# A change to a kernel

A Trainium2 kernel in raw Bass. Each change is traced through the code before it is run; then its result is given, and at the end why.

## The inputs

From the reference program:

~~~python
D_MODEL = 2048
BATCH = 1
SEQ = 256
DEPTH = 1
CHUNK = 64
EPS = 1e-6
N_MOD = 9
D_FF = 5632
SSD_D_INNER = 2048
SSD_HEAD_DIM = 64
SSD_HEADS = SSD_D_INNER // SSD_HEAD_DIM
SSD_GROUPS = 8
SSD_STATE = 128
SSD_CONV = 4
SSD_XBC = SSD_D_INNER + 2 * SSD_GROUPS * SSD_STATE
ATT_HEADS = 16
ATT_KV_HEADS = 4
ATT_HEAD_DIM = 128
ATT_WIDTH = ATT_HEADS * ATT_HEAD_DIM
ATT_KV_WIDTH = ATT_KV_HEADS * ATT_HEAD_DIM
IDX_HEADS = 16
IDX_HEAD_DIM = 64
TOPK_MAX = 256
Q_BLOCK = 128
ALIBI_MAX_BIAS = 8.0
N_BRANCH = 2
IN_SPLITS = (SSD_D_INNER, SSD_XBC, SSD_HEADS, ATT_WIDTH, ATT_KV_WIDTH, ATT_KV_WIDTH,
             IDX_HEADS * IDX_HEAD_DIM, IDX_HEAD_DIM, IDX_HEADS, N_BRANCH * D_MODEL)
D_IN_PROJ = sum(IN_SPLITS)
kernel_name = 'hybrid_ssd_dsa_macaron_block'
~~~

The reference program's inputs, by name, type and shape:

~~~text
x: float32 [1, 256, 2048]
c: float32 [1, 2048]
positions: int32 [1, 256]
w_ada: float32 [1, 2048, 18432]
b_ada: float32 [1, 18432]
norm_ffn1: float32 [1, 2048]
ffn1_w1: float32 [1, 2048, 5632]
ffn1_w3: float32 [1, 2048, 5632]
ffn1_w2: float32 [1, 5632, 2048]
norm_mix: float32 [1, 2048]
w_in: float32 [1, 2048, 14448]
ssd_conv_w: float32 [1, 4, 4096]
ssd_conv_b: float32 [1, 4096]
ssd_dt_bias: float32 [1, 32]
ssd_a_log: float32 [1, 32]
ssd_d: float32 [1, 32]
ssd_norm: float32 [1, 2048]
q_norm: float32 [1, 128]
k_norm: float32 [1, 128]
w_br_ssd: float32 [1, 2048, 2048]
w_br_att: float32 [1, 2048, 2048]
w_out: float32 [1, 2048, 2048]
norm_ffn2: float32 [1, 2048]
ffn2_w1: float32 [1, 2048, 5632]
ffn2_w3: float32 [1, 2048, 5632]
ffn2_w2: float32 [1, 5632, 2048]
~~~

## The kernel

This version passes the check below. Parts that the changes do not touch are left out, as marked.

~~~python
from contextlib import ExitStack
import numpy as np
import concourse.bass as bass
from concourse import mybir
F32 = mybir.dt.float32
F32R = mybir.dt.float32r
I32 = mybir.dt.int32
ALU = mybir.AluOpType
ACT = mybir.ActivationFunctionType
AX = mybir.AxisListType
P = 128
T = 256
HALF = T // P
D = 2048
KT = D // P
FF = 5632
NB = 512
FBLK = FF // NB
QB = D // NB
UNIT = 2 * NB
UPB = KT // 2
RAW = 4
SPLIT = 4
LAG = 3
EPS = 1e-6
CHUNK = 64
# ... lines 27 to 36 stand in the diff
ADA_MIXED = 3
ADA_MERGE = ADA_MIX + ADA_MIXED
ADA_FFN2 = ADA_MERGE + QB - 1
SSD_H = 32
# ... lines 41 to 61 left out
class At:
    def __init__(self, n0, per=0, trip=0):
        self.n0, self.per, self.trip = n0, per, trip
    def __add__(self, k):
        return At(self.n0 + k, self.per, self.trip)
    def slot(self, ring):
        assert self.per % ring == 0
        return self.n0 % ring
    def count(self, each=1, plus=0):
        n = self.n0 // each + plus
        if self.per == 0:
            return n
        assert self.per % each == 0
        return self.trip * (self.per // each) + n
def build(nc, x, c, positions, w_ada, b_ada, norm_ffn1, ffn1_w1, ffn1_w3, ffn1_w2, norm_mix, w_in,
# ... lines 77 to 79 left out
    base = [0]
# ... lines 81 to 83 left out
    def region(size):
        at = base[0]
        base[0] += (size + 31) // 32 * 32
        return at
    KB = 1024
# ... lines 89 to 91 left out
    xT_hi = place("xT_hi", region(KT * T * 4), [KT, T], F32R)
    xT_lo = place("xT_lo", region(KT * T * 4), [KT, T], F32R)
    xT_raw = place("xT_raw", base[0] - KT * T * 4, [KT, T])
# ... lines 95 to 100 left out
    badaT = place("badaT", region(144 * 4), [144])
    modT = place("modT", region(144 * 4), [144])
    cact = place("cact", region(KT * 4), [KT])
    ident = place("ident", region(P * 4), [P])
    upper = place("upper", region(P * 4), [P])
    ones = place("ones", region(P * 4), [P])
    scale_col = place("scale_col", region(KT * 4), [KT])
# ... lines 108 to 133 left out
    h_base = place("h_base", region(32), [8])
    h_rstd = place("h_rstd", region(32), [8])
    top8 = place("top8", region(HALF * 32), [HALF, 8])
# ... lines 137 to 143 stand in the diff
    silu_a = place("silu_a", at_temp + 20 * KB, [HALF, NB])
    act_tok = place("act_tok", at_temp + 24 * KB, [HALF, NB])
    aT_hi = place("aT_hi", at_temp + 28 * KB, [4, T], F32R)
    aT_lo = place("aT_lo", at_temp + 32 * KB, [4, T], F32R)
    norm_tmp = place("norm_tmp", at_temp + 20 * KB, [2, 2, T])
# ... lines 149 to 195 left out
    psum = ctx.enter_context(nc.psum_tensor("psum", [P, 8, NB], F32))
    def sem(name):
        return ctx.enter_context(nc.semaphore(name))
    raw_in = [sem(f"raw_in{k}") for k in range(RAW)]
    hi_ready = sem("hi_ready")
    split_ready = sem("split_ready")
# ... lines 202 to 207 stand in the diff
    c_in = sem("c_in")
    c_turned = sem("c_turned")
    c_ready = sem("c_ready")
    x_in = sem("x_in")
    consts = sem("consts")
    rows_turned = sem("rows_turned")
    cols_ready = sem("cols_ready")
    cact_ready = sem("cact_ready")
    squares = sem("squares")
    sums_ready = sem("sums_ready")
    staged = sem("staged")
# ... lines 219 to 223 left out
    scale_ready = sem("scale_ready")
    xn_turned = sem("xn_turned")
    xm_ready = sem("xm_ready")
    xhi_ready = sem("xhi_ready")
    xlo_ready = sem("xlo_ready")
# ... lines 229 to 328 left out
    Y_ADDS = [0, (FBLK + QB) * QB]
    Y_MIX = FBLK * QB
    ffn_w = [(ffn1_w1[0], ffn1_w3[0], ffn1_w2[0]), (ffn2_w1[0], ffn2_w3[0], ffn2_w2[0])]
    ffn_norm_col = [16, 48]
# ... lines 333 to 340 stand in the diff
    BODY = 2 * BLOCK
    mod_cols = lambda chunk: slice(chunk * KT, (chunk + 1) * KT)
    def rows_cols(w, row, cols):
        return w[row:row + 2 * P, cols].rearrange("(k p) n -> p k n", p=P)
    def span(start, size):
        return slice(start, start + size) if isinstance(start, int) else bass.ds(start, size)
    def ffn_sources(f, first, i):
        w1, w3, w2 = ffn_w[f]
        if first:
            cols = (slice(0, NB), slice(0, NB), slice(NB, 2 * NB))
            return [rows_cols((w1, w3, w1)[w], 2 * P * j, cols[w]) for w, j in FIRST_ORDER]
        w2_rows = w2[span(i * NB, NB), :]
        cols = span((i + 1) * NB, NB)
# ... lines 354 to 364 left out
    def merge_sources(b, trip):
        sl = (lambda base: slice(base, base + NB)) if b == 0 else (lambda base: bass.ds(trip * NB + (base + NB), NB))
        parts = block_sources(w_in[0], sl(G0)) + block_sources(w_in[0], sl(G0 + D))
        if b:
            parts += ffn_w2_sources(w_out[0][bass.ds(trip * NB, NB), :])
        return parts + block_sources(w_br_ssd[0], sl(0)) + block_sources(w_br_att[0], sl(0))
    def ada_source(e, k):
        return w_ada[0][k * P:(k + 1) * P, span(e * ADA_COLS, ADA_COLS)]
# ... lines 373 to 379 stand in the diff
        landed = deep + (merge - first) // ADA_RING
        if m.n0 < ffn2:
            return 2 + m.n0 % 2, (m + -merge).count(each=2, plus=landed + 1), m.count(plus=-1)
# ... lines 383 to 392 stand in the diff
        elif where == "trip":
            at = [6 + 2 * i for i in range(KT)]
        else:
            at = [1 + 2 * i for i in range(KT)]
        return at.index(w) if w in at else None
    def mixed_ada(n):
# ... lines 399 to 401 left out
        at = [1 + 27 * k // 16 for k in range(KT)]
# ... lines 403 to 411 left out
    def _(sp):
        def load_unit(n, source):
            s = n.slot(RAW)
            if n.n0 >= RAW:
                sp.wait_ge(split_ready, n.count(plus=1 - RAW))
            sp.dma_start(as2(raw[:, s, :]), source).then_inc(raw_in[s], 16)
        def load_ada(m, source):
            slot, _, free = ada_slot(m)
# ... lines 420 to 439 stand in the diff
                    e, k = divmod(i, KT)
                    e += (ADA_FIRST, ADA_FFN2)[f]
                    if f and i == 0:
                        sp.wait_ge(unit_done, n)
# ... lines 444 to 456 left out
            for n in range(MIX, M0):
                if n in FRONT_UNITS:
# ... lines 459 to 461 left out
                    sp.wait_ge(split_ready, n + 1 - RAW)
# ... lines 463 to 473 left out
            sp.wait_ge(logits_ready, HEADS)
# ... lines 475 to 482 left out
        for q in range(QB):
            cols = slice(q * NB, (q + 1) * NB)
            sp.wait_ge(h_ready, 2 * QB + q + 1)
            sp.dma_start(out[0].rearrange("(s p) d -> p s d", p=P)[:, :, cols], h[:, :, cols]).then_inc(stored, 16)
        sp.wait_ge(stored, 16 * QB)
    @block.gpsimd
    def _(pool):
        nc.gpsimd.memset(ident[:], 0.0).then_inc(consts, 1)
        nc.gpsimd.memset(upper[:], 1.0).then_inc(consts, 1)
        nc.gpsimd.memset(ones[:], 1.0).then_inc(consts, 1)
# ... lines 493 to 499 left out
        def inverse_root(dst, mid, src, size, signal):
            nc.gpsimd.tensor_scalar(mid, src, 1.0 / size, EPS, ALU.mult, ALU.add).then_inc(mean_ready, 1)
# ... lines 502 to 504 left out
        def norm(f):
            pool.wait_ge(sums_ready, f + 1)
            inverse_root(rstd[:], rbase[:], row_sums[:], D, rstd_ready)
            if f == 0:
                return
            pool.wait_ge(row_copied, f)
            rows = rstd_row[:].rearrange("p (o t) -> p o t", o=1).broadcast_to((P, 2, T))
            for j in range(UPB):
                pool.wait_ge(staged, UPB * f + j + 1)
                if j >= 2:
                    pool.wait_ge(xlo_ready, UPB * f + j - 1)
                nc.gpsimd.tensor_tensor(norm_tmp[:, j % 2], xT_raw[:, 2 * j:2 * j + 2, :], rows, ALU.mult).then_inc(xm_ready, 1)
# ... lines 517 to 544 left out
    def _(act):
# ... lines 546 to 550 left out
        nc.scalar.activation(cact[:], vecT[:, 0:KT], ACT.Silu).then_inc(cact_ready, 1)
        row = 0
        for v, count in ((c, 16), (norm_ffn1, 16), (norm_mix, 16), (norm_ffn2, 16), (ssd_norm, 16),
                         (ssd_conv_b, 32), (q_norm, 1), (k_norm, 1)):
# ... lines 555 to 567 left out
        def cast_units(upto):
            while done[0] < upto:
                cast(At(done[0]))
                done[0] += 1
        def cast(n):
            act.wait_ge(raw_in[n.slot(RAW)], n.count(each=RAW, plus=1) * 16)
            if n.n0 >= SPLIT:
                act.wait_ge(unit_done, n.count(plus=1 - SPLIT))
# ... lines 576 to 579 left out
            nc.scalar.activation(w_hi[:, n.slot(SPLIT), 0:size], raw[:, n.slot(RAW), 0:size], ACT.Copy).then_inc(hi_ready, 1)
        act.wait_ge(pos_in, 16 * 5)
        nc.scalar.activation(a_exp[:], a_exp[:], ACT.Exp).then_inc(a_exp_ready, 1)
        def square(f, q):
            cols = slice(q * NB, (q + 1) * NB)
# ... lines 585 to 588 left out
        def stage(f, j):
            act.wait_ge(xn_turned, UPB * f + j + 1)
            bank = turn_bank(f, j)
# ... lines 592 to 597 left out
            ins.then_inc(staged, 1)
        def norm_first():
            act.wait_ge(x_in, 16)
            for q in range(QB):
                square(0, q)
            act.wait_ge(rstd_ready, 1)
            for half in range(HALF):
                nc.scalar.activation(y[:, half, :], h[:, half, :], ACT.Copy, scale=rstd[:, half:half + 1]).then_inc(xn_ready, 1)
            for j in range(UPB):
                stage(0, j)
            cast_units(SPLIT)
        def turn_tail(f, n):
            for q in range(QB):
                cast_units(n + 2 * q + 5)
                act.wait_ge(h_ready, (f - 1) * QB + q + 1)
                square(f, q)
# ... lines 614 to 620 stand in the diff
        def gate_copy(k):
# ... lines 622 to 627 stand in the diff
            for j in range(UPB):
                act.wait_ge(xm_ready, UPB * f + j + 1)
                if f == 0:
                    ins = nc.scalar.activation(xT_hi[:, 2 * j:2 * j + 2, :], norm_tmp[:, j % 2], ACT.Copy)
                else:
                    for k in range(2):
                        col = mod_cols((0, 3, 6)[f]).start + 2 * j + k
                        ins = nc.scalar.activation(xT_hi[:, 2 * j + k, :], norm_tmp[:, j % 2, k, :], ACT.Identity,
                                                   bias=modT[:, col:col + 1])
# ... lines 637 to 646 stand in the diff
                ins = nc.scalar.activation(silu_a[:, s, :], psum[:, bank + s, :], ACT.Silu)
            ins.then_inc(silu_ready, 1)
        def act_hi(o, bank=4):
            act.wait_ge(act_turned, o.count(plus=1))
# ... lines 651 to 653 left out
        def ffn(f):
            n0 = ffn_base[f]
            o0 = f * FBLK
# ... lines 657 to 659 left out
            def second(n, o):
                for u in range(SECOND):
                    cast_units(n.n0 + u + 1)
                    if u == 4:
                        act.wait_ge(unit_done, n.n0)
                        silu(o + 1, FIRST_BANK[2])
                    if u == 7:
                        act_hi(o, 0)
            def hidden(n, o):
                for u in range(BLOCK):
                    if n.per:
                        cast(n + u)
                    else:
                        cast_units(n.n0 + u + 1)
                    if u == 7:
                        act_hi(o)
                    if u == UPB - 1 + LAG:
                        act.wait_ge(unit_done, (n + UPB).count())
                        silu(o + 1)
# ... lines 679 to 710 left out
        def conv_silu(b):
# ... lines 712 to 714 left out
            first = 0 if kind[b] == "xs" else 4 * i
            nc.scalar.activation(dst[:, first:first + 4, :], conv[:], ACT.Silu).then_inc(conv_out, 1)
# ... lines 717 to 907 left out
    def _(dve):
        done = [0]
        def sub(n):
            dve.wait_ge(hi_ready, n.count(plus=1))
            size = FRONT_KT * FRONT_COLS if n.per == 0 and n.n0 in FRONT_UNITS else UNIT
            nc.vector.tensor_tensor(w_lo[:, n.slot(SPLIT), 0:size], raw[:, n.slot(RAW), 0:size],
                                    w_hi[:, n.slot(SPLIT), 0:size], ALU.subtract).then_inc(split_ready, 1)
        def sub_units(upto):
            while done[0] < upto:
                sub(At(done[0]))
                done[0] += 1
# ... lines 919 to 922 left out
        def ada_add(m, k):
            slot, landed, _ = ada_slot(m)
            e = At(m.n0 // KT, m.per // KT, m.trip)
            acc, two = ada_acc_of(e)
            dve.wait_ge(ada_in[slot], landed * 16)
            src = ada_row(slot)
            if k == 0:
                if e.n0 >= (2 if two else 1):
                    dve.wait_ge(ada_summed, e.count(plus=-1 if two else 0))
                nc.vector.tensor_scalar(acc[:], src, cact[:, 0:1], None, ALU.mult).then_inc(ada_used, 1)
            else:
# ... lines 934 to 944 stand in the diff
            dve.wait_ge(rows_turned, 1)
            nc.vector.tensor_copy(vecT[:, KT:114], psum[:, 0, KT:114])
            nc.vector.tensor_copy(convT[:], psum[:, 0, 128:256])
            nc.vector.tensor_copy(badaT[:], psum[:, 0, 256:400]).then_inc(cols_ready, 1)
        def position_rows():
            dve.wait_ge(pos_in, 16 * 5)
            dve.wait_ge(cols_ready, 1)
            nc.vector.tensor_scalar(q_scale[:], vecT[:, 112:113], float(HD ** -0.5), None, ALU.mult).then_inc(q_scale_ready, 1)
            nc.vector.tensor_copy(key_pos[:], pos_row[:])
            nc.vector.tensor_copy(query_pos[:], pos_col[:]).then_inc(pos_ready, 1)
            dve.wait_ge(pos_ready, 1)
            nc.vector.tensor_scalar(pos_row[:], pos_row[:], 6, None, ALU.arith_shift_right)
            nc.vector.tensor_scalar(pos_col[:], pos_col[:], 6, None, ALU.arith_shift_right).then_inc(pos_ready, 1)
            dve.wait_ge(pos_ready, 2)
            nc.vector.tensor_copy(key_chunk[:], pos_row[:])
            nc.vector.tensor_copy(query_chunk[:], pos_col[:]).then_inc(pos_ready, 1)
        def sum_squares(f):
# ... lines 962 to 987 stand in the diff
                e, k = divmod(peeled[f], KT)
                e += (ADA_FIRST, ADA_FFN2)[f]
                ada_add(At(e * KT + k), k)
                peeled[f] += 1
        mixed = [MIX]
        def ada_mixed():
            while mixed[0] < done[0]:
                if mixed_ada(mixed[0]):
                    e, k = mixed_ada(mixed[0])
                    ada_add(At(e * KT + k), k)
                mixed[0] += 1
        def scale_out(f, mods, part=slice(0, KT)):
            dve.wait_ge(mod_ready, mods)
# ... lines 1001 to 1058 stand in the diff
            if o.n0:
                dve.wait_ge(act_turned, o.count())
            for s in range(HALF):
                ins = nc.vector.tensor_tensor(act_tok[:, s, :], silu_a[:, s, :], psum[:, bank + s, :], ALU.mult)
            ins.then_inc(prod_ready, 1)
        def act_lo(o, bank=4):
            dve.wait_ge(ahi_ready, o.count(plus=1))
# ... lines 1066 to 1070 left out
        def y_add(o, q, n, banks=(6, 4, 6, 4)):
            bank = banks[q]
            dve.wait_ge(unit_done, n.count())
            if o.n0 in (0, Y_MIX, Y_ADDS[1]) or o.per:
                dve.wait_ge(y_zero, 1 if o.n0 < Y_MIX else 2 if o.n0 < Y_ADDS[1] else 3)
# ... lines 1076 to 1081 left out
        def ffn(f):
            n0 = ffn_base[f]
            o0 = f * FBLK
# ... lines 1085 to 1087 left out
            def second(n, o, adds):
                for u in range(SECOND):
                    sub_units(n.n0 + u + 1)
                    ada_peeled(f)
                    if u == 2:
                        prod(o, n)
                    if u == 7:
                        act_lo(o, 0)
                    if u == 10:
                        prod(o + 1, n + UPB, 4)
                    if u in (12, 14):
                        q = (u - 12) // 2
                        y_add(adds + q, q, n + (UPB + 2 * q + 2), SECOND_BANKS)
            def hidden(n, o, adds, w0=0, ada=None, after_second=False):
                for u in range(BLOCK):
                    if n.per:
                        sub(n + u)
                        k = ada_unit_after("trip", w0 + u)
                        if ada and k is not None:
                            ada_add(At(ada.n0 * KT + k, KT, ada.trip), k)
                    else:
                        sub_units(n.n0 + u + 1)
                        ada_peeled(f)
                    if after_second and u in (0, 2):
                        q = 2 + u // 2
                        y_add(At(Y_ADDS[f] + q), q, n + (2 * q + 2 - UPB), SECOND_BANKS)
                    if u == 2 and not after_second:
                        prod(o, n)
                    if u == 7:
                        act_lo(o)
                    if u in (12, 14, 16, 18):
# ... lines 1119 to 1127 stand in the diff
                    hidden(At(n0 + PEELED + e * BLOCK, BODY, trip), At(o0 + 2 + e, 2, trip),
                           At(Y_ADDS[f] + (2 + e) * QB, 2 * QB, trip), e * BLOCK, piece if f == 0 else None)
                if f == 0:
                    mod_out(piece, 6)
# ... lines 1132 to 1139 left out
        def finish(n, adds, k, factor):
            for q in range(QB):
                sub_units(n.n0 + min(2 * q + 4, UPB))
                cols = slice(q * NB, (q + 1) * NB)
# ... lines 1144 to 1151 left out
                dve.wait_ge(y_added, adds + min(q + 1, QB - 1))
                nc.vector.scalar_tensor_tensor(out=y[:, :, cols], in0=gate, scalar=factor, in1=y[:, :, cols],
                                               op0=ALU.mult, op1=ALU.mult).then_inc(gated, 1)
# ... lines 1155 to 1160 left out
                bank = 4
                dve.wait_ge(unit_done, (n + (2 * q + 2)).count())
                dve.wait_ge(gated, steps_before + 2)
                nc.vector.scalar_tensor_tensor(out=y[:, :, cols], in0=gate, scalar=factor, in1=psum[:, bank:bank + HALF, :],
                                               op0=ALU.mult, op1=ALU.mult).then_inc(y_added, 1)
                dve.wait_ge(y_added, adds + q + 1)
                nc.vector.tensor_tensor(h[:, :, cols], h[:, :, cols], y[:, :, cols], ALU.add).then_inc(h_ready, 1)
        def pair(b):
            return 2 * (b % 2)
        def conv_tap(b, j):
# ... lines 1171 to 1174 left out
            for k in range(4):
                if j:
                    dve.wait_ge(taps, 12 * b + 4 * (j - 1) + k + 1)
                col = 32 * j + channel + k
                nc.vector.scalar_tensor_tensor(out=conv[:, k, :], in0=padded[:, b % 2, k, j:j + T],
                                               scalar=convT[:, col:col + 1], in1=conv[:, k, :],
                                               op0=ALU.mult, op1=ALU.add).then_inc(taps, 1)
# ... lines 1182 to 1191 left out
        def dt_rest(part):
# ... lines 1193 to 1210 left out
            nc.vector.scalar_tensor_tensor(out=dta[:], in0=dt[:], scalar=-1.0,
                                           in1=a_exp[:].rearrange("p (o n) -> p o n", o=1).broadcast_to((P, HALF, SSD_H)),
                                           op0=ALU.mult, op1=ALU.mult).then_inc(dta_ready, 1)
        def cum_out():
# ... lines 1215 to 1217 left out
            nc.vector.tensor_tensor(acum[:, 2, :], psum[:, 4, 64:96], acum[:, 0, :], ALU.add).then_inc(acum_ready, 1)
# ... lines 1219 to 1354 left out
        def merge_att(n, b):
            dve.wait_ge(unit_done, n.count())
            dve.wait_ge(pair_read[1], (b + NW // 2 + 1).count() if not b.per else At(NW // 2 + 1 + 2 * b.n0, 2, b.trip).count())
# ... lines 1358 to 1360 left out
            dve.wait_ge(pair_read[1], At(NW // 2 + 2 + 2 * b.n0, 2 if b.per else 0, b.trip).count())
            dve.wait_ge(pair_read[0], At(NW // 2 + 2 + 2 * b.n0, 2 if b.per else 0, b.trip).count())
            nc.vector.tensor_tensor(sg0[:], sg0[:], sg1[:], ALU.add).then_inc(merged, 1)
        def merged_lo(b):
            dve.wait_ge(m_hi, b.count(plus=1))
# ... lines 1366 to 1369 left out
        def mixer():
# ... lines 1371 to 1441 left out
            done[0] = MEND
            sub_units(MEND + LAG)
            merge_att(At(MEND), At(QB - 1))
# ... lines 1445 to 1451 stand in the diff
        norm(2)
        ffn(1)
    @block.tensor
    def _(pe):
        def turn(dst, src, rows_=P):
            return nc.tensor.transpose(dst, src, ident[0:rows_, 0:rows_])
        def unit(n, hi, lo, kt, bank, first, last):
            pe.wait_ge(split_ready, n.count(plus=1))
            s = n.slot(SPLIT)
            for half in range(HALF):
                toks = slice(half * P, (half + 1) * P)
                for k in range(2):
                    whi, wlo = w_hi[:, s, k * NB:(k + 1) * NB], w_lo[:, s, k * NB:(k + 1) * NB]
                    o = psum[:, bank + half, :]
                    a, b = first and k == 0, last and k == 1
                    nc.tensor.matmul(o, hi[:, kt + k, toks], whi, start=a, stop=False)
# ... lines 1468 to 1476 stand in the diff
            pe.wait_ge(prod_ready, o.count(plus=1))
            for k in range(4):
                for half in range(HALF):
# ... lines 1480 to 1488 stand in the diff
        turn(psum[:, 0, 256:384], badas[:, 0, :])
        turn(psum[:, 0, 384:400], badas[0:16, 1, :], 16).then_inc(rows_turned, 1)
        def turn_x(f, j, src):
            bank = turn_bank(f, j)
            for k in range(2):
                for half in range(HALF):
                    ins = turn(psum[:, bank, k * T + half * P:k * T + (half + 1) * P],
# ... lines 1496 to 1511 stand in the diff
                pe.wait_ge(staged, UPB * f + j - 1)
            turn_x(f, j, h)
        def turn_tail(f, u):
# ... lines 1515 to 1524 left out
        def ffn(f):
            n0 = ffn_base[f]
            o0 = f * FBLK
# ... lines 1528 to 1540 stand in the diff
                    unit(n + u, xT_hi, xT_lo, 2 * u, 4, u == 0, u == UPB - 1)
                for q in range(QB):
                    if q == 0:
                        pe.wait_ge(alo_ready, o.count(plus=1))
# ... lines 1545 to 1552 stand in the diff
                        unit(n + (UPB + 2 * q + k), aT_hi, aT_lo, 2 * k, SECOND_BANKS[q], k == 0, k == 1)
            def hidden(n, o, adds, mods=None, ada=None, after_second=False):
                pe.wait_ge(silu_ready, o.count(plus=1))
                if after_second:
                    pe.wait_ge(y_added, (adds + -2).count())
                for u in range(UPB):
                    if u == 5:
                        if adds.n0:
                            pe.wait_ge(y_added, adds.count())
                        turn_act(o)
                    unit(n + u, xT_hi, xT_lo, 2 * u, 0, u == 0, u == UPB - 1)
                for q in range(QB):
                    bank = 6 if q % 2 == 0 else 4
                    if q == 0:
                        pe.wait_ge(alo_ready, o.count(plus=1))
                        pe.wait_ge(mod_ready, mods.count())
                    if q >= 2:
                        pe.wait_ge(y_added, (adds + (q - 1)).count())
                    for k in range(2):
                        unit(n + (UPB + 2 * q + k), aT_hi, aT_lo, 2 * k, bank, k == 0, k == 1)
# ... lines 1573 to 1585 stand in the diff
                    hidden(At(n0 + PEELED + e * BLOCK, BODY, trip), At(o0 + 2 + e, 2, trip),
                           At(Y_ADDS[f] + (2 + e) * QB, 2 * QB, trip), piece, piece if f == 0 and e == 1 else None)
            n = At(n0 + FFN_UNITS - UPB)
            pe.wait_ge(silu_ready, o0 + FBLK)
            pe.wait_ge(mod_ready, (ADA_MIX, N_ADA)[f])
            turn_gate((2, 8)[f])
            turn_act(At(o0 + FBLK - 1))
            pe.wait_ge(alo_ready, o0 + FBLK)
            for q in range(QB):
                if q >= 2:
                    pe.wait_ge(y_added, Y_ADDS[f] + (FBLK - 1) * QB + q - 1)
                bank = 6 if q % 2 == 0 else 4
# ... lines 1598 to 1603 left out
        def fm_unit(n, kt, bank, first, last):
            pe.wait_ge(split_ready, n + 1)
            s = n % SPLIT
            for j in range(4):
                o = psum[:, bank + j // 2, (j % 2) * T:(j % 2 + 1) * T]
                for k in range(2):
                    cols = slice(k * NB + j * P, k * NB + (j + 1) * P)
# ... lines 1611 to 1626 left out
        def turn_gate(chunk):
            turn(psum[0:KT, 0, 0:P], modT[:, mod_cols(chunk)]).then_inc(gate_turned, 1)
        def plain(o, a, b, first=True, last=True):
# ... lines 1630 to 1639 left out
        def cumulate():
# ... lines 1641 to 1644 left out
            plain(psum[:, 4, 64:96], ones[:], dta[:, 0, :]).then_inc(cum_ready, 1)
# ... lines 1646 to 1663 left out
        def ssd_y(g):
# ... lines 1665 to 1667 left out
            if g == 2:
                pe.wait_ge(mod_ready, ADA_MERGE)
# ... lines 1670 to 1682 left out
        def index(j):
            if j == 0:
                qb = at_block["qi"] + 1
                pe.wait_ge(pair_read[(qb - 1) % 2], (qb - 1) // 2 + 1)
                pe.wait_ge(pair_read[qb % 2], qb // 2 + 1)
                pe.wait_ge(kiT_ready, 1)
            else:
                pe.wait_ge(rel_ready, j)
            pe.wait_ge(seg_ready, 6 if j < 4 else 7)
            for half in range(HALF):
                for e in range(2):
                    rows = slice(64 * e, 64 * e + 64)
                    ins = plain(psum[:, 5 + e, half * T:(half + 1) * T], qiT[rows, j, half * P:(half + 1) * P], kiT[rows, :])
            ins.then_inc(index_done, 1)
# ... lines 1697 to 1737 left out
        def turn_merged(b, adds=None):
# ... lines 1739 to 1748 left out
        def out_quarter(n, q, adds, tail=False):
            if q >= 2:
                pe.wait_ge(y_added, (adds + (q - 1)).count())
            bank = 6 if q % 2 == 0 else 4
# ... lines 1753 to 1758 left out
        def mixer():
# ... lines 1760 to 1802 left out
            for n in range(M0, M1):
# ... lines 1804 to 1807 left out
                part, u = divmod(n - M0, UPB)
# ... lines 1809 to 1836 left out
        def merge_unit(n, part, u, reads):
# ... lines 1838 to 1843 left out
            hi, lo = ((xT_hi, xT_lo), (xT_hi, xT_lo), (yT_hi, yT_lo), (oT_hi, oT_lo))[part]
# ... lines 1845 to 1884 left out
~~~

## The check

Each version is built for the chip and then run in the instruction-level simulator with its race detector on. The run must end, and the outputs must be finite and agree with the reference within bounds. A version can fail by a data race, a semaphore race, a deadlock, NaN or inf, wrong values, a read of memory that it has not written, or a refusal by the build. The simulator fills memory that was never written with NaN and refuses most reads of bytes that still belong to an earlier tile. The race detector takes semaphore waits and drains, with what follows from them, as order. Queue order serves between TensorE's matmuls and transposes, except in the row-tile case below; on another engine it does not order a compute instruction's write after an earlier compute instruction's read, whatever the distance. It also counts as data races, when nothing orders them, two engines on one PSUM bank and 32-partition quadrant, reads included; two matmuls from different row tiles of one tiling mode into one bank and quadrant; and two Pool instructions in which different Q7 cores both read or both write the same 16 partitions, the cores being counted from each operand's start partition. A wait on an engine's compute instruction covers its earlier compute instructions. Most reads of SBUF or PSUM bytes last written under another tensor's name are refused, padding included.

## Change 1, to the kernel above

~~~diff
--- before.py
+++ after.py
@@ -27,10 +27,11 @@
 N_MOD = 9
 ADA_COLS = 1024
 ADA_RING = 4
-ADA_DEEP = 12
+ADA_DEEP = 8
 N_ADA = N_MOD * D // ADA_COLS
 ADA_FIRST = 4
-ADA_ORDER = (0, 2, 1, 3)
+ADA_SHARE = (1, 6, 11, 17, 22, 27, 33, 38, 43, 49, 54, 60)
+N_SHARE = len(ADA_SHARE)
 ADA_PEELED = 2
 TRIPS = (FBLK - 3) // 2
 ADA_MIX = ADA_FIRST + ADA_PEELED + TRIPS
@@ -137,7 +138,7 @@
     row_max = place("row_max", region(16), [2, HALF])
     row_sum = place("row_sum", region(16), [2, HALF])
     row_inv = place("row_inv", region(16), [2, HALF])
-    at_temp = base[0]
+    at_temp = (base[0] + P - 1) // P * P
     ada_raw = place("ada_raw", at_temp, [ADA_RING, ADA_COLS])
     ada_more = place("ada_more", at_temp + 52 * KB, [ADA_DEEP - ADA_RING, ADA_COLS])
     ada_acc = [place("ada_acc0", at_temp + 16 * KB, [ADA_COLS]), place("ada_acc1", at_temp + 40 * KB, [ADA_COLS])]
@@ -202,6 +203,7 @@
     unit_done = sem("unit_done")
     ada_in = [sem(f"ada_in{k}") for k in range(ADA_DEEP)]
     ada_used = sem("ada_used")
+    ada_taken = sem("ada_taken")
     ada_summed = sem("ada_summed")
     mod_ready = sem("mod_ready")
     rows_in = sem("rows_in")
@@ -333,8 +335,12 @@
     FIRST = 3 * UPB
     FIRST_ORDER = [(w, j) for j in range(UPB) for w in range(3)]
     FIRST_BANK = (0, 2, 6)
-    LOW = FIRST // 2
+    UNIT_LOADS = (13, 15, 16, 17, 25, 26, 27, 28, 34, 35, 37, 39, 44, 46, 48, 49, 53, 55, 60, 62)
+    UNIT_SPLITS = (None, 18, 19, 20, 26, 27, 29, 31, 36, 38, 40, 41, 45, 47, 52, 54, 56, 57, 61, 63)
     W1_DONE = FIRST - 2
+    SETS = QB
+    PER_SET = FIRST // SETS
+    LATE = 20
     BLOCK = 3 * UPB
     SECOND = 2 * UPB
     PEELED = FIRST + SECOND + BLOCK
@@ -373,7 +379,7 @@
     def ada_slot(m):
         first, merge, ffn2 = ADA_FIRST * KT, ADA_MERGE * KT, ADA_FFN2 * KT
         if m.n0 < first:
-            return m.n0 % ADA_DEEP, m.n0 // ADA_DEEP + 1, m.n0 + 1 - ADA_DEEP if m.n0 >= ADA_DEEP else None
+            return m.n0 % ADA_DEEP, m.n0 // ADA_DEEP + 1, None
         deep = (first + ADA_DEEP - 1) // ADA_DEEP
         if m.n0 < merge:
             return m.n0 % ADA_RING, (m + -first).count(each=ADA_RING, plus=deep + 1), m.count(plus=1 - ADA_RING)
@@ -383,10 +389,18 @@
         slot = m.n0 % ADA_RING
         before = landed + ((ffn2 - merge) // 2 if slot >= 2 else 0)
         return slot, (m + -ffn2).count(each=ADA_RING, plus=before + 1), max(m.n0 + 1 - ADA_RING, ffn2)
+    def first_source(m):
+        q, k = divmod(m, KT)
+        both = w_ada[0][k * P:(k + 1) * P, 0:2 * D].rearrange("p (c n) -> p c n", c=2)
+        return both[:, :, q * NB:(q + 1) * NB]
     def ada_row(slot):
         return ada_raw[:, slot, :] if slot < ADA_RING else ada_more[:, slot - ADA_RING, :]
+    def ada_shared(m):
+        return sum(1 for i in ADA_SHARE if i < m)
+    def ada_own(m):
+        return m - ada_shared(m)
     def ada_at(i):
-        return 14 + i * 11 // 8
+        return LATE + i * 5 // 4
     def ada_unit_after(where, w):
         if where == "peeled":
             at = [ada_at(i) for i in range(ADA_PEELED * KT)]
@@ -420,20 +434,27 @@
             if free is not None:
                 sp.wait_ge(ada_used, free)
             sp.dma_start(ada_row(slot), source).then_inc(ada_in[slot], 16)
-        early = {22: range(0, RAW), 39: range(4, 6), 41: range(6, 8), 43: range(8, 9), 44: range(9, 10), 47: range(10, 11)}
-        early.update({49 + 2 * i: range(11 + i, 12 + i) for i in range(5)})
+        def load_first(m):
+            slot = m % ADA_DEEP
+            old = m - ADA_DEEP
+            if old in ADA_SHARE:
+                sp.wait_ge(ada_taken, ada_shared(old + 1))
+            elif old >= 0:
+                sp.wait_ge(ada_used, ada_own(old + 1))
+            sp.dma_start(ada_row(slot).rearrange("p (c n) -> p c n", c=2), first_source(m)).then_inc(ada_in[slot], 16)
         first_sources = ffn_sources(0, True, 0)
-        for m in range(ADA_FIRST * KT):
-            load_ada(At(m), ada_source(ADA_ORDER[m // KT], m % KT))
-            for u in early.get(m, ()):
+        for m in range(SETS * KT):
+            load_first(m)
+            if m == 1:
+                sp.dma_start(h[:], x[0].rearrange("(s p) d -> p s d", p=P)).then_inc(x_in, 16)
+            if m in UNIT_LOADS:
+                u = UNIT_LOADS.index(m)
                 load_unit(At(u), first_sources[u])
-            if m == UPB:
-                sp.dma_start(h[:], x[0].rearrange("(s p) d -> p s d", p=P)).then_inc(x_in, 16)
         for f in range(2):
             n = ffn_base[f]
             peeled = ffn_sources(f, True, 0) + ffn_sources(f, False, 0) + ffn_sources(f, False, 1)
             for u, source in enumerate(peeled):
-                if f or u >= 4 * RAW:
+                if f or u >= LATE:
                     load_unit(At(n + u), source)
                 i = ada_unit_after("peeled", u)
                 if i is not None:
@@ -614,7 +635,7 @@
                 if f == 1 and q == QB - 1:
                     act.dma_start(h_dram, h[:]).then_inc(h_spilled, 16)
                 if q == 0:
-                    act.wait_ge(scale_ready, f + 2)
+                    act.wait_ge(scale_ready, SETS + f)
                 stage(f, 2 * q)
                 cast_units(n + 2 * q + 6)
                 stage(f, 2 * q + 1)
@@ -622,6 +643,7 @@
             act.wait_ge(gate_turned, k + 1)
             nc.scalar.activation(gate_rows[0:KT, :], psum[0:KT, 0, 0:P], ACT.Copy).then_inc(gate_copied, 1)
         def norm(f):
+            FIRST_CASTS = {1: 8, 3: 14, 5: LATE}
             if f:
                 act.wait_ge(row_ready, f)
                 nc.scalar.activation(rstd_row[:], psum[:, 4, 0:T], ACT.Copy).then_inc(row_copied, 1)
@@ -637,10 +659,8 @@
                 ins.then_inc(xhi_ready, 1)
                 if f:
                     cast_units((0, MIX, ffn_base[1])[f] + j + 2)
-                elif j == 2:
-                    cast_units(SPLIT + 1)
-                elif j == 3:
-                    cast_units(LOW + SPLIT)
+                elif j in FIRST_CASTS:
+                    cast_units(FIRST_CASTS[j])
         def silu(o, bank=0):
             act.wait_ge(prod_ready, o.count()) if o.n0 else None
             for s in range(HALF):
@@ -934,11 +954,16 @@
                 dve.wait_ge(ada_used, m.count())
                 nc.vector.scalar_tensor_tensor(out=acc[:], in0=src, scalar=cact[:, k:k + 1], in1=acc[:],
                                                op0=ALU.mult, op1=ALU.add).then_inc(ada_used, 1)
-        def mod_out(e, bank):
-            piece = e.count() if e.per or e.n0 >= ADA_FIRST else ADA_ORDER[e.n0]
-            cols = span(piece * 8, 8)
-            dve.wait_ge(ada_summed, e.count(plus=1))
-            nc.vector.tensor_tensor(modT[:, cols], psum[:, bank, 0:8], badaT[:, cols], ALU.add).then_inc(mod_ready, 1)
+        def mod_out(e, bank, sets=1):
+            cols = span(e.count() * 8, 8 * sets)
+            dve.wait_ge(ada_summed, e.count(plus=sets))
+            nc.vector.tensor_tensor(modT[:, cols], psum[:, bank, 0:8 * sets], badaT[:, cols], ALU.add).then_inc(mod_ready, sets)
+        def mod_first(e):
+            def quarter(t):
+                return t[:, 0:2 * KT].rearrange("p (c k) -> p c k", c=2)[:, :, 4 * e:4 * e + 4]
+            dve.wait_ge(ada_summed, e + 1)
+            nc.vector.tensor_tensor(quarter(modT), psum[:, 4 + e % 2, 0:8].rearrange("p (c k) -> p c k", c=2),
+                                    quarter(badaT), ALU.add).then_inc(mod_ready, 1)
         dve.wait_ge(c_turned, 1)
         nc.vector.tensor_copy(vecT[:, 0:KT], psum[:, 1, 0:KT]).then_inc(c_ready, 1)
         def columns():
@@ -962,26 +987,19 @@
             dve.wait_ge(squares, QB * (f + 1))
             nc.vector.tensor_reduce(row_sums[:], ssum[:], AX.X, ALU.add).then_inc(sums_ready, 1)
         dve.wait_ge(cact_ready, 1)
-        def ada_first(e, k):
-            ada_add(At(e * KT + k), k)
-            if (e, k) == (0, 8):
-                columns()
-            if (e, k) == (0, 12):
-                position_rows()
-            if (e, k) == (1, 1):
-                sum_squares(0)
-            if (e, k) in ((1, 3), (3, 14)):
-                mod_out(At(e - 1), 4)
-            if e == 1 and k >= 14:
-                sub_units(2 * (k - 13))
-            m = e * KT + k
-            if 38 <= m < 50 and m % 2 == 1:
-                sub_units(6 + (m - 37) // 2)
-            if m in (55, 58, 61, 63):
-                sub_units(13 + (55, 58, 61, 63).index(m))
-        for e in range(2):
-            for k in range(KT):
-                ada_first(e, k)
+        def ada_first(m):
+            e, k = divmod(m, KT)
+            acc, slot = ada_acc[e % 2], m % ADA_DEEP
+            dve.wait_ge(ada_in[slot], (m // ADA_DEEP + 1) * 16)
+            if k == 0:
+                if e >= 2:
+                    dve.wait_ge(ada_summed, e - 1)
+                ins = nc.vector.tensor_scalar(acc[:], ada_row(slot), cact[:, 0:1], None, ALU.mult)
+            else:
+                dve.wait_ge(ada_used, ada_own(m))
+                ins = nc.vector.scalar_tensor_tensor(out=acc[:], in0=ada_row(slot), scalar=cact[:, k:k + 1], in1=acc[:],
+                                                     op0=ALU.mult, op1=ALU.add)
+            ins.then_inc(ada_used, 1 + N_SHARE if m == SETS * KT - 1 else 1)
         peeled = [0, 0]
         def ada_peeled(f):
             while peeled[f] < ADA_PEELED * KT and done[0] > ffn_base[f] + ada_at(peeled[f]):
@@ -1001,58 +1019,64 @@
             nc.vector.scalar_tensor_tensor(out=scale_col[:, part], in0=modT[:, mod_cols((1, 4, 7)[f])][:, part], scalar=1.0,
                                            in1=vecT[:, 16 * (f + 1):16 * (f + 1) + KT][:, part], op0=ALU.add,
                                            op1=ALU.mult).then_inc(scale_ready, 1)
+        def lo(f, j):
+            shift = mod_cols((0, 3, 6)[f]).start
+            dve.wait_ge(xhi_ready, UPB * f + j + 1)
+            if f == 0:
+                ins = nc.vector.tensor_tensor(xT_lo[:, 2 * j:2 * j + 2, :], norm_tmp[:, j % 2], xT_hi[:, 2 * j:2 * j + 2, :],
+                                              ALU.subtract)
+            else:
+                for k in range(2):
+                    col = 2 * j + k
+                    ins = nc.vector.scalar_tensor_tensor(out=xT_lo[:, col, :], in0=norm_tmp[:, j % 2, k, :],
+                                                         scalar=modT[:, shift + col:shift + col + 1], in1=xT_hi[:, col, :],
+                                                         op0=ALU.add, op1=ALU.subtract)
+            ins.then_inc(xlo_ready, 1)
+        def norm_set(e):
+            mod_first(e)
+            scale_out(0, e + 1, slice(4 * e, 4 * e + 4))
+            dve.wait_ge(scale_ready, e + 1)
+            for j in (2 * e, 2 * e + 1):
+                dve.wait_ge(staged, j + 1)
+                if j >= 2:
+                    dve.wait_ge(xlo_ready, j - 1)
+                for k in range(2):
+                    col = 2 * j + k
+                    ins = nc.vector.tensor_scalar(norm_tmp[:, j % 2, k, :], xT_raw[:, col, :], scale_col[:, col:col + 1],
+                                                  modT[:, col:col + 1], ALU.mult, ALU.add)
+                ins.then_inc(xm_ready, 1)
+        def norm_first():
+            for m in range(SETS * KT):
+                e, k = divmod(m, KT)
+                if m not in ADA_SHARE:
+                    ada_first(m)
+                if m == 8:
+                    columns()
+                if m == 9:
+                    sum_squares(0)
+                if m == 12:
+                    position_rows()
+                if e and k == 1:
+                    norm_set(e - 1)
+                    if e == 1:
+                        sub_units(1)
+                    lo(0, 2 * e - 2)
+                    lo(0, 2 * e - 1)
+                if m in UNIT_SPLITS:
+                    sub_units(UNIT_SPLITS.index(m) + 1)
+            norm_set(SETS - 1)
+            lo(0, UPB - 2)
+            lo(0, UPB - 1)
         def norm(f):
             first = (0, MIX, ffn_base[1])[f]
-            if f == 0:
-                first_pieces = [(e, k) for e in (2, 3) for k in range(KT)]
-            else:
-                sum_squares(f)
-                sub_units(first + 2)
-            shift = mod_cols((0, 3, 6)[f]).start
-            def lo(j):
-                dve.wait_ge(xhi_ready, UPB * f + j + 1)
-                if f == 0:
-                    ins = nc.vector.tensor_tensor(xT_lo[:, 2 * j:2 * j + 2, :], norm_tmp[:, j % 2], xT_hi[:, 2 * j:2 * j + 2, :],
-                                                  ALU.subtract)
-                else:
-                    for k in range(2):
-                        col = 2 * j + k
-                        ins = nc.vector.scalar_tensor_tensor(out=xT_lo[:, col, :], in0=norm_tmp[:, j % 2, k, :],
-                                                             scalar=modT[:, shift + col:shift + col + 1], in1=xT_hi[:, col, :],
-                                                             op0=ALU.add, op1=ALU.subtract)
-                ins.then_inc(xlo_ready, 1)
+            sum_squares(f)
+            sub_units(first + 2)
             for j in range(UPB):
-                if f == 0:
-                    if j % (UPB // 2) == 0:
-                        i = j // (UPB // 2)
-                        mod_out(At(2 * i + 1), 4)
-                        scale_out(0, 2 * i + 2, slice(2 * j, 2 * j + UPB))
-                        dve.wait_ge(scale_ready, i + 1)
-                    dve.wait_ge(staged, j + 1)
-                    if j >= 2:
-                        dve.wait_ge(xlo_ready, j - 1)
-                    for k in range(2):
-                        col = 2 * j + k
-                        ins = nc.vector.tensor_scalar(norm_tmp[:, j % 2, k, :], xT_raw[:, col, :], scale_col[:, col:col + 1],
-                                                      modT[:, shift + col:shift + col + 1], ALU.mult, ALU.add)
-                    ins.then_inc(xm_ready, 1)
-                if j and not (f == 0 and j == UPB // 2):
-                    lo(j - 1)
-                if f == 0:
-                    if j < UPB // 2:
-                        piece = j + j // 2
-                        for e, k in first_pieces[piece:piece + 1 + j % 2]:
-                            ada_first(e, k)
-                        if j >= 2:
-                            sub_units(j + 3)
-                    if j == UPB // 2 - 1:
-                        lo(j)
-                        for e, k in first_pieces[piece + 2:]:
-                            ada_first(e, k)
-                elif j:
+                if j:
+                    lo(f, j - 1)
                     sub_units(first + j + 2)
                     ada_mixed() if f == 1 else ada_peeled(1)
-            lo(UPB - 1)
+            lo(f, UPB - 1)
         def prod(o, n, bank=2):
             dve.wait_ge(unit_done, n.count())
             dve.wait_ge(silu_ready, o.count(plus=1))
@@ -1119,9 +1143,8 @@
                         q = (u - 12) // 2
                         y_add(adds + q, q, n + (UPB + 2 * q + 2))
             second(At(n0 + FIRST), At(o0), At(Y_ADDS[f]))
-            mod_out(At((ADA_FIRST, ADA_FFN2)[f]), 6)
             hidden(At(n0 + FIRST + SECOND), At(o0 + 1), At(Y_ADDS[f] + QB), after_second=True)
-            mod_out(At((ADA_FIRST, ADA_FFN2)[f] + 1), 6)
+            mod_out(At((ADA_FIRST, ADA_FFN2)[f]), 6, ADA_PEELED)
             with dve.Fori(0, TRIPS) as trip:
                 piece = At(ADA_FIRST + ADA_PEELED, 1, trip)
                 for e in range(2):
@@ -1445,7 +1468,7 @@
             merged_lo(At(QB - 1))
             scale_out(2, ADA_FFN2)
             finish(At(MEND), Y_MIX + (QB - 1) * QB, 1, 1.0)
-        norm(0)
+        norm_first()
         ffn(0)
         norm(1)
         mixer()
@@ -1468,9 +1491,9 @@
                     nc.tensor.matmul(o, hi[:, kt + k, toks], wlo, start=False, stop=False)
                     ins = nc.tensor.matmul(o, lo[:, kt + k, toks], whi, start=False, stop=b)
             ins.then_inc(unit_done, 1)
-        def sum_ada(bank, acc=ada_acc[0]):
+        def sum_ada(bank, acc=ada_acc[0], at=0):
             for j in range(8):
-                ins = nc.tensor.matmul(psum[:, bank, j:j + 1], acc[:, j * P:(j + 1) * P], ones[:, 0:1],
+                ins = nc.tensor.matmul(psum[:, bank, at + j:at + j + 1], acc[:, j * P:(j + 1) * P], ones[:, 0:1],
                                        start=True, stop=True)
             ins.then_inc(ada_summed, 1)
         def turn_act(o, bank=4):
@@ -1480,9 +1503,27 @@
                     ins = turn(psum[:, bank + k // 2, (k % 2) * T + half * P:(k % 2) * T + (half + 1) * P],
                                act_tok[:, half, k * P:(k + 1) * P])
             ins.then_inc(act_turned, 1)
+        def share(i):
+            m = ADA_SHARE[i]
+            e, k = divmod(m, KT)
+            first = m == min(a for a in ADA_SHARE if a // KT == e)
+            if first and e >= 2:
+                pe.wait_ge(mod_ready, e - 1)
+            slot = m % ADA_DEEP
+            pe.wait_ge(cact_ready, 1)
+            pe.wait_ge(ada_in[slot], (m // ADA_DEEP + 1) * 16)
+            for j in range(8):
+                ins = nc.tensor.matmul(psum[:, 4 + e % 2, j:j + 1], ada_row(slot)[:, j * P:(j + 1) * P], cact[:, k:k + 1],
+                                       start=first and j == 0, stop=False, skip_group_check=True)
+            ins.then_inc(ada_taken, 1)
+        def share_set(e, part):
+            mine = [i for i, m in enumerate(ADA_SHARE) if m // KT == e]
+            for i in mine[part:part + 1]:
+                share(i)
         pe.wait_ge(consts, 6)
         pe.wait_ge(c_in, 16)
         turn(psum[:, 1, 0:KT], c_row[0:KT, :], KT).then_inc(c_turned, 1)
+        share_set(0, 0)
         pe.wait_ge(rows_in, 16 * 11)
         turn(psum[:, 0, 0:114], vecs[0:114, :], 114)
         turn(psum[:, 0, 128:256], convs[:])
@@ -1496,16 +1537,23 @@
                                src[:, half, (2 * j + k) * P:(2 * j + k + 1) * P])
             ins.then_inc(xn_turned, 1)
         def sum_first(e):
-            pe.wait_ge(ada_used, (e + 1) * KT)
-            pe.wait_ge(mod_ready, e) if e else pe.wait_ge(cols_ready, 1)
-            sum_ada(4, ada_acc[e % 2])
-        sum_first(0)
+            last = (e + 1) * KT
+            pe.wait_ge(ada_used, last if e == SETS - 1 else ada_own(last))
+            opened = any(m // KT == e for m in ADA_SHARE)
+            if not opened and e >= 2:
+                pe.wait_ge(mod_ready, e - 1)
+            for j in range(8):
+                ins = nc.tensor.matmul(psum[:, 4 + e % 2, j:j + 1], ada_acc[e % 2][:, j * P:(j + 1) * P], ones[:, 0:1],
+                                       start=not opened and j == 0, stop=True, skip_group_check=True)
+            ins.then_inc(ada_summed, 1)
+        share_set(0, 1)
+        share_set(0, 2)
         pe.wait_ge(xn_ready, 2)
         for j in range(UPB):
             if j >= 2:
                 pe.wait_ge(staged, j - 1)
             turn_x(0, j, y)
-        sum_first(1)
+        sum_first(0)
         def turn_h(f, j):
             pe.wait_ge(h_ready, (f - 1) * QB + j // 2 + 1)
             if j >= 2:
@@ -1528,13 +1576,16 @@
             for u, (w, j) in enumerate(FIRST_ORDER):
                 if u == 0:
                     pe.wait_ge(staged, UPB * (2 * f + 1))
-                if f == 0 and u == LOW:
-                    sum_first(2)
-                    sum_first(3)
+                e, i = divmod(u, PER_SET)
+                if f == 0 and e + 1 < SETS:
+                    if i % 2 == 0:
+                        share_set(e + 1, i // 2)
+                    if i == PER_SET - 2:
+                        sum_first(e + 1)
                 if w == 0:
                     pe.wait_ge(xlo_ready, UPB * 2 * f + j + 1)
                 unit(At(n0 + u), xT_hi, xT_lo, 2 * j, FIRST_BANK[w], j == 0, j == UPB - 1)
-            def second(n, o, adds, ada):
+            def second(n, o, adds):
                 for u in range(UPB):
                     if u == 5:
                         turn_act(o, 0)
@@ -1545,8 +1596,6 @@
                     if q == 2:
                         pe.wait_ge(y_added, (adds + 1).count())
                         pe.wait_ge(silu_ready, o.count(plus=2))
-                        pe.wait_ge(ada_used, (ada.n0 + 1) * KT)
-                        sum_ada(6, ada_acc[ada.n0 % 2])
                     if q == 3:
                         pe.wait_ge(prod_ready, o.count(plus=2))
                     for k in range(2):
@@ -1573,13 +1622,17 @@
                 for u in range(UPB):
                     if 2 * UPB + u == ADA_SUM_AT:
                         pe.wait_ge(y_added, (adds + QB).count())
-                        if ada:
-                            pe.wait_ge(ada_used, At((ada.n0 + 1) * KT, ada.per * KT, ada.trip).count())
-                            sum_ada(6, ada_acc[0 if ada.per else ada.n0 % 2])
+                        if ada and ada.per:
+                            pe.wait_ge(ada_used, At((ada.n0 + 1) * KT, KT, ada.trip).count())
+                            sum_ada(6)
+                        elif ada:
+                            for i in range(ADA_PEELED):
+                                pe.wait_ge(ada_used, (ada.n0 + i + 1) * KT)
+                                sum_ada(6, ada_acc[(ada.n0 + i) % 2], 8 * i)
                     unit(n + (2 * UPB + u), xT_hi, xT_lo, 2 * u, 2, u == 0, u == UPB - 1)
             ada0 = (ADA_FIRST, ADA_FFN2)[f]
-            second(At(n0 + FIRST), At(o0), At(Y_ADDS[f]), At(ada0))
-            hidden(At(n0 + FIRST + SECOND), At(o0 + 1), At(Y_ADDS[f] + QB), At(ada0 + 1), At(ada0 + 1), after_second=True)
+            second(At(n0 + FIRST), At(o0), At(Y_ADDS[f]))
+            hidden(At(n0 + FIRST + SECOND), At(o0 + 1), At(Y_ADDS[f] + QB), At(ada0), At(ada0), after_second=True)
             with pe.Fori(0, TRIPS) as trip:
                 piece = At(ada0 + ADA_PEELED, 1 if f == 0 else 0, trip)
                 for e in range(2):
~~~

### Trace

1. Hunks in order.
- `ADA_DEEP` 12 to 8, `ADA_SHARE` (12 pieces for TensorE) replaces `ADA_ORDER`.
- `at_temp` rounded up to 128 bytes, `ada_more` has 4 rows.
- New semaphore `ada_taken`.
- `UNIT_LOADS`, `UNIT_SPLITS`, `SETS`=4, `PER_SET`=6, `LATE`=20.
- `ada_slot` returns no free count for first pieces. New `first_source`, `ada_shared`, `ada_own`. `ada_at` = 20 + 5i//4.
- SP: `load_first`, x after m=1, units 0..19 loaded early.
- ACT: `scale_ready` wait `SETS + f`, `FIRST_CASTS`.
- DVE: `mod_out(sets)`, `mod_first` (banks 4/5), `ada_first`, `lo`, `norm_set`, `norm_first`, one `mod_out` of two pieces.
- PE: `sum_ada(at)`, `share`, `sum_first`, shares inside `FIRST_ORDER`, both peeled sums now in `hidden`.

2. Slot reuse in the first phase. `load_first(8)`: old=0, `ada_used >= ada_own(1)`=1, met by `ada_first(0)`. m=9: old=1 is shared, `ada_taken >= 1`. m=63: old=55, eleven shares lie below 56, so `ada_own(56)`=45, the count after piece 55. The last piece adds 13 to 51 and gives 64. Piece 64 takes slot 0 with free = 61, met only by that jump; deep = 71//8 = 8, landed 9, and slot 0 had 8 loads. Consistent.

3. Does piece 64 overwrite slot 4? No, ring 4 uses slots 0..3, whose last first-phase pieces are 56..59, all DVE's. Piece 60 is in `ada_more` row 0, read by `share(11)` before the units of set 2; later users of that region are left out.

4. Accumulators. m=32 waits `ada_summed >= 1` before overwriting `ada_acc[0]`, m=48 waits 2, piece 64 waits 3 if `two`. No shared index has k=0. `sum_first(0)` waits `ada_own(16)`=13, `sum_first(3)` waits 64. Closed.

5. Banks 4/5. Each set has three shares: (1,6,11), (17,22,27), (33,38,43), (49,54,60). The first matmul has `start=True`. The Trainium skill, "PSUM — Partial Sum Buffer", says this clears the written-bits of the whole bank on the written quadrants, so columns 1..7 overwrite on first touch and add afterwards. Set 2 reopens bank 4 behind `mod_ready >= 1`, set 3 bank 5 behind `mod_ready >= 2`. `mod_first(e)` reads bank 4+e%2 while PE writes the other one. `FIRST_BANK` uses 0-3 and 6-7. `second` writes 4/5 after unit 23, whose j=7 needs `xlo_ready >= 8`, which follows `mod_first(3)`. `turn_bank` is left out; a turn into bank 4 for f=0 between the shares and `sum_first(0)` cannot be checked here.

6. Values. Column (c,kk) of set e holds output c*D + e*512 + kk*128 + p, matching `quarter` columns c*16+4e+kk. `share` contracts raw rows with `cact[:, k]`, both fp32 in SBUF, as in `sum_ada`. `badaT` is written by `columns()` at m=8 on DVE; `position_rows` waits `cols_ready >= 1` before `mod_first(0)`. Ordered.

7. Early cycle. `share(0)` needs `cact_ready`, from `c_turned`, issued before it. `columns()` needs `rows_turned`, after `share(0)` only. Shares 6 and 11 need loads 6 and 11; load 11 needs `ada_own(4)`=3. `xn_ready` needs `sum_squares(0)` at m=9. Load 14 needs `ada_taken >= 2`. Nothing loops back.

8. Unit chain, set 0. SP loads unit u after piece `UNIT_LOADS[u]`, waiting split u-4. ACT casts 0..3, then waits `xm_ready` 1,2, then casts 4..7. DVE at m=17 (shared, so no piece): `norm_set(0)` needs `sum_first(0)`, which needs `staged >= 6` and 13 own pieces. ACT stages precede casts. `sub_units(1)` needs unit 0, loaded at 13. Unit 3 loads after load 17 (old 9, own). Splits 1..3 follow at m=18..20. Load 19 needs `ada_taken` 3, done. PE u=0 `share(17)`, u=2 `share(22)`: load 22 needs piece 14 used. Load 25 needs the share of 17; unit 4 needs split 0. Cast 4 needs unit 0 done. DVE m=26 splits unit 4 after load 26 (old 18). PE u=4: `share(27)`, load 27 follows unit 5's load (split 1). Then `sum_first(1)` needs `ada_own(32)`=26, so DVE must pass m=31's piece.

9. Can DVE reach piece 31 while PE stands at u=4 with units 0..3 done? Splits at m=26, 27, 29 are units 4, 5, 6, needing `unit_done` 1, 2, 3. Met. Loads: 30 needs the share of 22, 31 needs piece 23; units 6, 7 need splits 2, 3. Piece 31 precedes split 7, and cast 7 needs `unit_done` 4, met. PE runs 4, 5, and at u=6 `share(33)`: load 33 needs piece 25. `norm_set(1)` at m=33 gives `xlo` 4.

10. Set 1 to 2. ACT j=2,3, then casts 8..13. At u=10 `sum_first(2)` needs piece 47. Splits before it: 36, 38, 40, 41, 45 are units 8..12, needing `unit_done` 5..9; units 0..9 are done. Units 6..9 need `xlo` 3 and 4. Load 35 needs share 27, load 41 share 33, load 46 share 38 (u=8, load 38 after unit 10's load, split 6). `share(43)` at u=10: load 43 after unit 11's load (split 7). Unit 12 loads at 44 with split 8, unit 13 at 46 with split 9. Split 13 at m=47 needs `unit_done` 10, met. ACT then is free for j=4 before m=49. No block.

11. Set 3. Load 48 then unit 14 (split 10), load 49, unit 15 (split 11). u=12 `share(49)`. Load 51 needs share 43. Splits 14, 15, 16, 17 at 52, 54, 56, 57 need `unit_done` 11..14. Unit 16 loads at 53 with split 12. u=14 `share(54)`, load 54 follows. Load 57 needs share 49. u=16 `share(60)`: load 60 follows unit 17's load (split 13) and piece 52. `sum_first(3)` needs piece 63; split 18 at m=61 needs `unit_done` 15, unit 18 loaded at 60 with split 14. Load 62 needs share 54. Split 19 needs 16 done, met. Closed.

12. Peeled pieces. PEELED = 64; `ada_at(31)` = 20+38 = 58 < 64. `ADA_SUM_AT` is left out. In `hidden` from unit 40, PE at w=16+u waits `ada_used >= 96`, needing split 58 issued, cast needing `unit_done` 55, with at least 56 done. SP loads piece 31 after unit 58. Piece 80 overwrites `ada_acc[1]` behind `ada_summed >= 4` if `two`; `ada_acc_of` is left out, and the passing `sum_ada(6, ada_acc[ada.n0 % 2])` shows two accumulators. For f=1, `ADA_FFN2` = 16, the first piece waits 15 summed.

13. `mod_ready`. After four sets it is 4, and `hidden` now waits `ada0`=4 (16 for f=1). `mod_out(…, 2)` reads columns 0:16 of bank 6 behind `ada_summed >= 6` and jumps to 6; the trip waits `piece` = 6. The `start=True` matmuls clear bits, not data. The sums follow `y_added >= adds+QB`. `scale_ready` is 4 after the sets, so f=1 waits 5. Consistent.

14. `norm_tmp` reuse: `xlo_ready >= j-1` covers ACT's read through `xhi_ready`. `ada_more` shrinks by 16 KiB.

15. No fault follows from the printed lines. The riskiest access is the open accumulation in bank 4 across `turn_x`, which rests on the unseen `turn_bank`; its reuse is closed by `pe.wait_ge(mod_ready, e - 1)`. Second is the jump of `ada_used` from 51 to 64 under waits for 61..64, met by one increment only. The forecast is a pass.

Verdict before the run: it passes the check (chance of passing: 66 in 100).

### Result

The version passed the check. It also gave the right result on a Trainium2 chip.

## Why change 1 passed

A near version failed with a data race:

~~~text
PsumBankConflict: PSUM bank conflict (core 0): DVE READ(psum) and the earlier PE WRITE(psum) both use PSUM bank 6, partitions 0-31, and nothing orders them: the earlier instruction is PE instruction #917 and engine DVE is only synchronized with PE instructions through #909.
Prior Instruction I-9729 :  PE Matmult out=[dt.float32@psum_set+3087:[[4096, 128], [1, 1]]] in=[dt.float32@ones_64_set:[[128, 128], [1, 1]], dt.float32@ada_acc1_101_set+896:[[1024, 128], [1, 128]]] start_tensor_calc=True stop_tensor_calc=True tile_size=(128, 128) tile_position=(0, 0)  update:S[ada_summed]++1
[cut]
~~~

From that version to this one:

~~~diff
--- before.py
+++ after.py
@@ -955,8 +955,8 @@
                 nc.vector.scalar_tensor_tensor(out=acc[:], in0=src, scalar=cact[:, k:k + 1], in1=acc[:],
                                                op0=ALU.mult, op1=ALU.add).then_inc(ada_used, 1)
-        def mod_out(e, bank, at=0):
-            cols = span(e.count() * 8, 8)
-            dve.wait_ge(ada_summed, e.count(plus=1))
-            nc.vector.tensor_tensor(modT[:, cols], psum[:, bank, at:at + 8], badaT[:, cols], ALU.add).then_inc(mod_ready, 1)
+        def mod_out(e, bank, sets=1):
+            cols = span(e.count() * 8, 8 * sets)
+            dve.wait_ge(ada_summed, e.count(plus=sets))
+            nc.vector.tensor_tensor(modT[:, cols], psum[:, bank, 0:8 * sets], badaT[:, cols], ALU.add).then_inc(mod_ready, sets)
         def mod_first(e):
             def quarter(t):
@@ -1145,6 +1145,5 @@
             second(At(n0 + FIRST), At(o0), At(Y_ADDS[f]))
             hidden(At(n0 + FIRST + SECOND), At(o0 + 1), At(Y_ADDS[f] + QB), after_second=True)
-            mod_out(At((ADA_FIRST, ADA_FFN2)[f]), 6)
-            mod_out(At((ADA_FIRST, ADA_FFN2)[f] + 1), 6, 8)
+            mod_out(At((ADA_FIRST, ADA_FFN2)[f]), 6, ADA_PEELED)
             with dve.Fori(0, TRIPS) as trip:
                 piece = At(ADA_FIRST + ADA_PEELED, 1, trip)
~~~

The tightest place is bank 6 in the peeled `hidden`. The change puts both peeled sums there: `sum_ada(6, ada_acc[(ada.n0 + i) % 2], 8 * i)` writes columns 0:8, raises `ada_summed` to 5, then writes columns 8:16 and raises it to 6 (for f=0, after four first sets). The rule, from the Trainium skill, "PSUM — Partial Sum Buffer", and applied by the check: two engines on one bank and quadrant collide even on disjoint columns, so the guard goes by bank.

The line that keeps it right is `dve.wait_ge(ada_summed, e.count(plus=sets))` with `sets = ADA_PEELED`. It waits for 4+2 = 6, so the single read of `psum[:, bank, 0:8 * sets]` follows both sums.

The near version called `mod_out` twice. The first call waited `plus=1`, that is 5, and read columns 0:8 while the second sum could still be writing. The message fits: the unordered matmul reads `ada_acc1` at +896 (j=7) and writes psum +3087 = 6×512+15. #909 to #917 spans eight matmuls. The DVE read is not printed, but the two versions differ only in `mod_out` and its calls, and the first call is the one that waits for the first sum alone.

Before the change each call had its own sum in columns 0:8, and `hidden` waited `At(ada0 + 1)` on `mod_ready` before the second.

The trace in hindsight. The forecast was right. Step 13 decided it: `mod_out(…, 2)` reads columns 0:16 of bank 6 behind `ada_summed >= 6`. It gave the closing wait but did not name the bank conflict, and step 15 ranked bank 4 above it.

Step 15 is right about the jump: SP's waits for pieces 64..67 are 61..64, and 51+13 = 64 meets them in one increment. Step 3 is false in "before the units of set 2": `share(11)` is issued at u=16, after units 12..15, as step 11 says, so it precedes only units 16 onward.

Steps 3, 5 and 12 rested on left-out lines (`ada_more` users, `turn_bank`, `ada_acc_of`, `ADA_SUM_AT`). The pass and the right chip result settle those doubts for the runs made.

When a change packs two TensorE results into different columns of one PSUM bank, check that every VectorE or ScalarE read of that bank waits for the count of the last matmul group into it, not only the group whose columns it reads, or that TensorE waits for that read before it issues the next group.
